# A change to a kernel

A Trainium2 kernel in raw Bass. Each change is traced through the code before it is run; then its result is given, and at the end why.

## The inputs

From the reference program:

~~~python
D_MODEL = 1024
BATCH = 1
SEQ = 512
DEPTH = 2
N_EVEN = (DEPTH + 1) // 2
N_ODD = DEPTH // 2
MIX_WIDTH = D_MODEL
EPS = 1e-6
HG_DIM = 128
HG_WIDTH = MIX_WIDTH // 2
HG_HEADS = HG_WIDTH // HG_DIM
DA_HEAD_DIM = 64
DA_V_DIM = 2 * DA_HEAD_DIM
DA_WIDTH = MIX_WIDTH - HG_WIDTH
DA_HEADS = DA_WIDTH // DA_V_DIM
DA_QK_WIDTH = DA_HEADS * 2 * DA_HEAD_DIM
Q_BLOCK = 128
GLA_HEADS = 4
GLA_DK = MIX_WIDTH // 2 // GLA_HEADS
GLA_DV = MIX_WIDTH // GLA_HEADS
GLA_GATE_RANK = 16
GLA_TAU = 16.0
CHUNK = 64
N_GROUPS = 4
EXPERTS_PER_GROUP = 4
N_EXPERTS = N_GROUPS * EXPERTS_PER_GROUP
TOP_K = 2
D_EXPERT = D_MODEL // 2
EVEN_SIZES = (HG_WIDTH, HG_WIDTH, HG_WIDTH, HG_WIDTH, DA_QK_WIDTH, DA_QK_WIDTH, DA_WIDTH)
EVEN_IN = 3584
ODD_SIZES = (GLA_HEADS * GLA_DK, GLA_HEADS * GLA_DK, GLA_HEADS * GLA_DV, MIX_WIDTH, GLA_GATE_RANK)
ODD_IN = 3088
kernel_name = 'hybrid_hgrn2_diffattn_gla_hmoe'
~~~

The reference program's inputs, by name, type and shape:

~~~text
x: float32 [1, 512, 1024]
attn_norm: float32 [2, 1024]
ffn_norm: float32 [2, 1024]
even_w_in: float32 [1, 1024, 3584]
even_w_out: float32 [1, 1024, 1024]
hg_lb_logits: float32 [1, 512]
hg_o_norm: float32 [1, 128]
da_q_norm: float32 [1, 64]
da_k_norm: float32 [1, 64]
da_lambda: float32 [1, 4, 64]
da_subln: float32 [1, 128]
odd_w_in: float32 [1, 1024, 3088]
gla_w_alpha: float32 [1, 16, 512]
gla_b_alpha: float32 [1, 512]
gla_o_norm: float32 [1, 256]
odd_w_out: float32 [1, 1024, 1024]
moe_w_group: float32 [2, 1024, 4]
moe_b_group: float32 [2, 4]
moe_w_router: float32 [2, 4, 1024, 4]
moe_b_router: float32 [2, 4, 4]
moe_w_gate: float32 [2, 16, 1024, 512]
moe_w_up: float32 [2, 16, 1024, 512]
moe_w_down: float32 [2, 16, 512, 1024]
~~~

## The kernel

This version passes the check below. Parts that the changes do not touch are left out, as marked.

~~~python
from contextlib import ExitStack
import concourse.bass as bass
from concourse import mybir
F32 = mybir.dt.float32
F32R = mybir.dt.float32r
I32 = mybir.dt.int32
U8 = mybir.dt.uint8
ALU = mybir.AluOpType
ACT = mybir.ActivationFunctionType
AX = mybir.AxisListType.X
P = 128
EPS = 1e-6
NEG = -1e30
class PsumBanks:
    def __init__(self, full, free):
        self.full, self.free = full, free
        self.count = [0] * 8
        self.last = [None] * 8
        self.uses = {}
    def plan(self, key, banks):
        s = banks[0]
        before = sorted({self.last[b] for b in banks if self.last[b] is not None})
        self.count[s] += 1
        self.uses[key] = (s, self.count[s], before)
        for b in banks:
            self.last[b] = (s, self.count[s])
    def plan_loop(self, key, banks, rounds):
        s = banks[0]
        self.uses[key] = (s, self.count[s] + 1, [])
        self.count[s] += rounds
        for b in banks:
            self.last[b] = (s, self.count[s])
    def acquire(self, pe, key):
        for s, n in self.uses[key][2]:
            pe.wait_ge(self.free[s], n)
    def acquire_in_loop(self, pe, key, i):
        s, n, _ = self.uses[key]
        pe.wait_ge(self.free[s], i + (n - 1))
    def wait_full(self, eng, key, i=0):
        s, n, _ = self.uses[key]
        eng.wait_ge(self.full[s], i + n)
    def filled(self, key):
        return self.full[self.uses[key][0]]
    def freed(self, key):
        return self.free[self.uses[key][0]]
class Chain:
    def __init__(self, eng, sem):
        self.eng, self.sem, self.n, self.i, self.per = eng, sem, 0, None, 0
    def __call__(self, ins):
        self.n += 1
        ins.then_inc(self.sem, 1)
        if self.i is None:
            self.eng.wait_ge(self.sem, self.n)
        else:
            self.eng.wait_ge(self.sem, self.i * self.per + self.n)
    def enter(self, i, per):
        self.i, self.per, self.start = i, per, self.n
    def leave(self, rounds):
        assert self.n - self.start == self.per
        self.n = self.start + self.per * rounds
        self.i = None
def build(nc, t):
    x_in = t["x"]
    B, T, D = x_in.shape
    NT = T // P
    KD = D // P
    NL = t["attn_norm"].shape[0]
    HW = t["hg_lb_logits"].shape[1]
    NH = 4
    DK = P
    DVS = (t["hg_o_norm"].shape[1], t["gla_o_norm"].shape[1])
    DA_D = t["da_q_norm"].shape[1]
    RANK = t["gla_w_alpha"].shape[1]
    NG, EPG = t["moe_w_group"].shape[2], t["moe_w_router"].shape[3]
    NE = NG * EPG
    NR = NG + NE
    DE = t["moe_w_gate"].shape[3]
    CAP = 96
    NX = (2 * T - 1) // CAP
    NB = NE + NX
    NBC = 32
    NEVER = (NE - 1) * CAP
    FULLS = T // CAP
    GC = 512
    LAM0 = 0.2
    QSCALE = float(DK) ** -0.5
    DASCALE = float(DA_D) ** -0.5
    GATE_SCALE = 1.0 / 16.0
    LEVELS = 7
    assert NG == EPG
    assert (B, NT, KD, NL, HW, DE, NH * DVS[1]) == (1, 4, 8, 2, 512, 512, D) and NB <= NBC
    EVEN = [("dv", 6), ("dq", 4), ("dk", 5), ("f", 1), ("q", 0), ("v", 2), ("g", 3)]
    ODD = [("v", 2), ("q", 0), ("k", 1), ("v2", 3), ("g", 4), ("g2", 5)]
    MIX = [EVEN, ODD]
# ... lines 95 to 135 left out
            def weighted(n):
                return [("gw", *rest[n][1:])] if rest[n][2] in ("g", "g2") else []
# ... lines 138 to 159 left out
    def norm_steps(n):
        u = [("proj", n // 2, MIX[n // 2][0][0], i) for i in range(NT)]
        halves = [("half", *k[1:]) for k in u]
        x, stat, h, hT = ([(kind, n, i) for i in range(NT)] for kind in ("x", "stat", "h", "hT"))
        own = [("split", n // 2, 0, q) for q in range(4)]
        if n == 0:
            return [stat[0], stat[1], h[0], own[0], hT[0], *own[1:], h[1], halves[0], hT[1], stat[2], h[2], u[0], hT[2], stat[3],
                    h[3], u[1], hT[3], u[2], halves[3], u[3]]
        p = [("p", n, i) for i in range(NT)]
        return [x[0], x[1], p[0], own[0], stat[0], h[0], p[1], own[1], hT[0], own[2], own[3], stat[1], halves[0], h[1],
                x[2], p[2], hT[1], stat[2], u[0], h[2], x[3], p[3], hT[2], stat[3], u[1], h[3], hT[3], u[2],
                halves[3], u[3]]
    sums = [[("x", 0), ("x", 1), ("p", 0), ("p", 1), ("x", 2), ("p", 2), ("x", 3), ("p", 3)],
            [("x", 0), ("x", 1), ("x", 2), ("p", 0), ("p", 1), ("x", 3), ("p", 2), ("p", 3)]]
    def x_count(l, kind, i):
        if kind == "wo":
            return 4 * NT * l + i + 1
        upto = sums[l][:sums[l].index((kind, i)) + 1]
        return 4 * NT * l + NT + sum(2 if k == "x" else 1 for k, _ in upto)
# ... lines 179 to 181 left out
        def next_group(s):
            g = names.index(s[2]) if s[0] == "proj" else len(names) + s[2]
            return [("split", l, g + 1, q) for q in range(4)] if g < len(names) + 1 else [()] * 4
# ... lines 185 to 191 left out
    STEPS = [with_splits(l, norm_steps(2 * l) + mixer_steps(l)) for l in range(NL)]
    NBK = [NH * dv // GC for dv in DVS]
    ctx = ExitStack()
    with ctx:
# ... lines 196 to 198 left out
        def at(name, shape, dt, offset):
            return nc.alloc_sbuf_tensor_at(name, shape, dt, offset=offset)
        def size_of(shape, dt):
            n = 1 if dt == U8 else 4
            for s in shape[1:]:
                n *= s
            return n + (-n % 64)
        def sb(name, shape, dt=F32):
            o = cursor[0]
            cursor[0] += size_of(shape, dt)
            return at(name, shape, dt, o)
        def sem(name):
            return ctx.enter_context(nc.semaphore(name))
        x = sb("x_sb", [P, NT, D])
        KB = 1024
# ... lines 214 to 217 left out
        PIECES = 6
# ... lines 219 to 225 left out
        iota_f = sb("iota_free", [P, P])
# ... lines 227 to 260 left out
        def ar(name, kb, shape, dt=F32):
            return at(name, shape, dt, arena + kb * KB)
# ... lines 263 to 265 left out
        Q, K, C = ar("Q", 48, [P, NH, T]), ar("K", 56, [P, NH, T]), ar("C", 64, [P, NH, T])
        keT = ar("keT", 64, [P, NT - 1, NH * P])
        G = ar("G", 72, [P, NT, D])
# ... lines 269 to 274 left out
        AT = ar("AT", 96, [P, NT, NH, P])
        S = [[ar(f"S{l}_{i}", kb, [P, NH, DVS[l]]) for i, kb in enumerate(kbs)]
             for l, kbs in enumerate(((104, 106, 108), (104, 108, 88)))]
        QE = Q[:].rearrange("p h n -> p (h n)")
        ii, jj, xx, m1_, m2_ = (at(name, [P, P], I32, arena + 104 * KB + 4 * P * n) for n, name in enumerate(
            ("iota_i", "iota_j", "iota_x", "mask_1", "mask_2")))
        lbt = at("lb_tmp", [P, 2, NH], F32, arena + 104 * KB + 4 * P * 5)
        assert arena + 112 * KB <= nc.sbuf_usable_end
        def wgtT(par):
            return G[:, par, 0:GC]
        def stag(par):
            return G[:, 2 + par, 0:GC]
        xg = ar("xg", 16, [P, D])
        xgTh, xgTl = ar("xgT_high", 20, [P, 2, KD, CAP], F32R), ar("xgT_low", 26, [P, 2, KD, CAP], F32R)
        xgT = ar("xgT", 20, [P, KD, CAP])
        whi = ar("weight_high", 64, [P, 2, KD, GC], F32R)
        yg = [at(f"yg{k}", [P, D], F32, o) for k, o in enumerate(
            [arena + (48 + 4 * k) * KB for k in range(4)] + [ring + 48 * KB, ring + 52 * KB, arena + 68 * KB, arena + 72 * KB])]
        y_last = ar("y_last", 64, [P, D])
        yb = at("yb", [P, D], F32, ring + 48 * KB)
        ex = at("ex", [P, DE], F32, ring + 52 * KB)
        act = at("act", [P, DE], F32, ring + 54 * KB)
        cursor[0] = arena + 96 * KB
        actT = at("actT", [P, DE // P, CAP], F32, cursor[0])
        actTh = sb("actT_high", [P, DE // P, CAP], F32R)
        actTl = sb("actT_low", [P, DE // P, CAP], F32R)
        ohj = sb("ohj", [P, 2 * NT, CAP])
        ohb = sb("ohb", [P, 2 * NT, NBC])
        lastT = sb("last_onehot_T", [CAP, T])
        idx = sb("idx", [CAP, NBC], I32)
        idxcol = sb("idxcol", [CAP, 1], I32)
        rt = {}
        for name, shape in dict(
            L=[NT, NR], ge=[NT * (NG + 1), NG, NG], dif=[NT * (NG + 1), NG, NG], cnt=[NT * (NG + 1), NG],
            nth=[2, NT, NG + 1, NG], gmax=[NT], eg=[NT, NG], gsum=[NT], m12=[2, NT], e2=[NT], den=[NT],
            wt=[2, NT], OH=[2, NT, NE], tok=[2, NT, NE], M=[NT + 1, NE], R=[NT + 1, NE], rk=[2, NT], nx=[NE], off=[NE],
            q=[NT, NE], j=[NT, NE], b=[NT, NE], tA=[2, NT, NE], bc=[2, NT], jc=[2, NT], jz=[2, NT], sl=[2, NT],
            w_of=[2, NT], w_last=[NT], ein=[16, NE],
            ein2=[16, NE], eidf=[16],
        ).items():
            if name == "ein":
                oh0 = at("first_onehot", [P, NT, CAP], F32, cursor[0])
            rt[name] = sb("r_" + name, [P] + shape)
        slot = sb("slot", [P, 2, NT], I32)
        assert cursor[0] <= nc.sbuf_usable_end
        w_places = [arena + 48 * KB, ring + 16 * KB, ring, ring + 32 * KB, arena + 32 * KB, arena]
        ew = [at(f"expert_w{j}", [P, KD, GC], F32, o) for j, o in enumerate(w_places)]
        ew_lo = [at(f"expert_w_low{j}", [P, KD, GC], F32R, o) for j, o in enumerate(w_places)]
        PS = ctx.enter_context(nc.psum_tensor("PS", [P, 8, GC], F32))
        hbuf = [nc.dram_tensor(f"h_rows{l}", (T, D), F32).ap() for l in range(NL)]
        ybuf = [nc.dram_tensor(f"y_rows{l}", (NB * CAP, D), F32).ap() for l in range(NL)]
# ... lines 326 to 338 left out
        rw_loaded = sem("router_loaded")
        consts = sem("consts_ready")
        masks_ready = sem("masks_ready")
        v_step, a_step = sem("vector_step"), sem("scalar_step")
# ... lines 343 to 378 left out
        def stage_root(what, u):
            return NT + (NT if what == "dk" else 0) + u + 1
        def in_parts(s):
            return s[0] != "xT"
        def unit_bank(s):
            return s[3] % 2 if s[1] == 0 and s[2] in ("dk", "f", "q") else s[3]
# ... lines 385 to 445 left out
        def bank(key):
            return PS[:, bk.uses[key][0], :]
        def wide(key, dv):
            b = bk.uses[key][0]
            return PS[:, b:b + NH * dv // GC, :].rearrange("p a b -> p (a b)")
        def expert_loop(eng, body, link=None):
# ... lines 452 to 465 left out
        SPLITS = 4
        KS = KD // SPLITS
        GATE, DOWN, UP, LAST = 2, 3, 4, 3 * NE - 1
        def place(l, p0, par):
            return (p0 + 3 * par) % 6
        def wait_loaded(eng, l, p0, b, par):
            r = (p0 + 3 * par) // 6
            eng.wait_ge(ew_loaded[place(l, p0, par)], b * 8 + (16 * (8 * l + r + 1) - 8 * par))
        def high_count(l, pos, part):
            return SPLITS * (3 * NE * l + pos) + part + 1
        LOWS = 3 * SPLITS - 1
        def low_count(l, pos, part):
            done = SPLITS * (pos - 2) - (pos - 2) // 3
            return (SPLITS * (3 * NE - 2) - (NE - 1)) * l + done + part + 1
        def parts(l, p0, par, part):
            j = place(l, p0, par)
            r = slice(part * KS, (part + 1) * KS)
            return ew[j][:, r], whi[:, (p0 + par) % 2, r], ew_lo[j][:, r]
        def odd_half(a, e):
            return a.rearrange("p (m two j) -> p m two j", two=2, j=1 << (e - 1))[:, :, 1]
        def piece(g, q):
            n = 4 * g + q
            r = slice(2 * q, 2 * q + 2)
            return n, raw[g % 2][:, r], g_hi[:, n % PIECES], raw_lo[g % 2][:, r]
        def group_k(g, k):
            return g_hi[:, (4 * g + k // 2) % PIECES, k % 2], raw_lo[g % 2][:, k]
        def scaled_count(l, e, p):
            return (2 * LEVELS + 3) * l + (2 * e + p if e else 1)
        block = ctx.enter_context(nc.Block())
        @block.sync
        def _(sp):
            def load_group(n, src):
                if n - 2 in reader:
                    bk.wait_full(sp, reader[n - 2])
                sp.dma_start(raw[n % 2][:], src).then_inc(w_loaded[n % 2], 16)
            def cols(w, c):
                return w[:, c * GC:(c + 1) * GC].rearrange("(k p) n -> p k n", p=P)
            def param(dst, src, s):
                sp.dma_start(dst, src, allow_slow_non_contiguous=True).then_inc(s, 16)
            def load_heads_params():
                param(lb[:, 0:NH], t["hg_lb_logits"][0].rearrange("(h p) -> p h", p=P), par1)
                for half in range(2):
                    param(dqw[half * DA_D:(half + 1) * DA_D, :], t["da_q_norm"].rearrange("a n -> n a"), par1)
                    param(dkw[half * DA_D:(half + 1) * DA_D, :], t["da_k_norm"].rearrange("a n -> n a"), par1)
                param(lamv[:], t["da_lambda"].rearrange("a b n -> a (b n)").broadcast_to([P, 4 * DA_D]), par1)
                param(subw[:], t["da_subln"].broadcast_to([P, DVS[0]]), par1)
                param(onw[:, 0:DVS[0]], t["hg_o_norm"].broadcast_to([P, DVS[0]]), on_loaded)
            def load_router(l):
                param(rw[:, :, 0:NG], t["moe_w_group"][l].rearrange("(k p) g -> p k g", p=P), rw_loaded)
                for g in range(NG):
                    param(rw[:, :, NG + g * EPG:NG + (g + 1) * EPG],
                          t["moe_w_router"][l, g].rearrange("(k p) e -> p k e", p=P), rw_loaded)
                param(nwT[:], t["ffn_norm"][l].rearrange("(k p) -> p k", p=P), rw_loaded)
                param(rb[:, 0:NG], t["moe_b_group"][l:l + 1, :].broadcast_to([P, NG]), rw_loaded)
                param(rb[:, NG:], t["moe_b_router"][l:l + 1].rearrange("a g e -> a (g e)").broadcast_to([P, NE]),
                      rw_loaded)
            def load_late_params(l):
                n = 2 * l + 1
                sp.wait_ge(h_ready, NT * n)
                param(normw[:], t["ffn_norm"][l:l + 1, :].broadcast_to([P, D]), nw_loaded)
                load_router(l)
                if l == 0:
                    param(balpha[:], t["gla_b_alpha"][0].rearrange("(h p) -> p h", p=P), par2)
                    param(walpha[0:RANK, :], t["gla_w_alpha"][0], par2)
                    param(wa[:], t["odd_w_in"][0][:, NH * 2 * DK + 2 * D:].rearrange("(k p) n -> p k n", p=P), par2)
# ... lines 531 to 536 left out
            for l in range(NL):
# ... lines 538 to 547 left out
                def load(name, e, dst, done):
                    src = t["moe_w_" + name][l, bass.ds(e, 1)].rearrange("a (k p) n -> p (a k) n", p=P)
                    if name == "down":
                        dst = dst.rearrange("p (k c) n -> p k (c n)", c=2)
                    sp.dma_start(dst, src).then_inc(done, 16)
                def expert(name, e, p0, par=0):
                    j = place(l, p0, par)
                    load(name, e, ew[j][:], ew_loaded[j])
                def taken(name, b):
                    bk.wait_full(sp, (name, l), b)
                    sp.sem_inc(group_taken, 1)
# ... lines 559 to 571 left out
                def block_loads(b, par, before="down"):
                    taken(before, b - 1 if before == "down" else b)
                    expert("down", b + 1, DOWN + 3, par)
                    taken("up", b)
                    expert("up", b + 2, UP + 3, par)
                    if not (isinstance(b, int) and b == NE - 3):
                        taken("gate", b + 1)
                        expert("gate", b + 3, GATE + 6, par)
# ... lines 580 to 614 left out
        def _(pool):
            pool.memset(ident[:], 0.0).then_inc(consts, 1)
            pool.memset(ones[:], 1.0).then_inc(consts, 1)
            pool.memset(negmask[:], 0.0).then_inc(consts, 1)
            pool.memset(neghalf[:], -0.5).then_inc(consts, 1)
            pool.wait_ge(consts, 4)
            pool.affine_select(out=ident[:], in_=ident[:], compare_op=ALU.not_equal, fill=1.0, base=0,
                               pattern=[[-1, P]], channel_multiplier=1).then_inc(consts, 1)
            pool.affine_select(out=triu[:], in_=ones[:], compare_op=ALU.is_gt, fill=0.0, base=0,
                               pattern=[[1, P]], channel_multiplier=-1).then_inc(consts, 1)
            pool.affine_select(out=negmask[:], in_=negmask[:], compare_op=ALU.is_ge, fill=NEG, base=0,
                               pattern=[[-1, P]], channel_multiplier=1).then_inc(consts, 1)
            pool.iota(iota_f[:], [[1, P]], base=0, channel_multiplier=0,
                      allow_small_or_imprecise_dtypes=True).then_inc(consts, 1)
            pool.iota(tok_id[:], [[P, NT]], base=0, channel_multiplier=1,
                      allow_small_or_imprecise_dtypes=True).then_inc(consts, 1)
            pool.iota(ii[:], [[1, P]], base=0, channel_multiplier=0).then_inc(consts, 1)
            pool.iota(jj[:], [[0, P]], base=0, channel_multiplier=1).then_inc(consts, 1)
            pool.memset(y_last[0:CAP, :], 0.0).then_inc(zero_ready, 1)
            def store_zeros():
                pool.wait_ge(zero_ready, 1)
                for l in range(NL):
                    pool.dma_start(ybuf[l][NEVER:NEVER + CAP, :], y_last[0:CAP, :]).then_inc(zero_stored, 16)
            def gather(l, b, col, n0, done):
                pool.tensor_copy(idxcol[:], idx[:, bass.ds(b, 1)]).then_inc(col, 1)
                pool.wait_ge(col, n0)
                pool.sem_inc(gather_issued, 1)
                pool.indirect_dma_start(xg[0:CAP, :], None, hbuf[l][:], bass.IndirectOffsetOnAxis(idxcol[:], 0)
                                        ).then_inc(done, 16)
            roots = [0]
            def power(dst):
                roots[0] += 1
                pool.wait_ge(mean_ready, roots[0])
                pool.tensor_tensor(dst, dst, neghalf[:, 0:dst.shape[-1]], ALU.pow).then_inc(root_ready, 1)
            def gather_outputs(l, rows):
                for k in range(2 * NT):
                    i, c = divmod(k, 2)
                    if k == 5:
                        bk.wait_full(pool, ("actT", l), NE - 1)
                    pool.indirect_dma_start(yg[k][:], None, ybuf[l][0:rows], bass.IndirectOffsetOnAxis(
                        slot[:, c, i:i + 1], 0)).then_inc(yg_sem[k], 16)
            for l in range(NL):
# ... lines 657 to 670 left out
                def next_rows(b):
                    bk.wait_full(pool, ("xgT", l), b - 1)
                    gather(l, b, idxcol_ready, b + (l * (NE - 2) - 1), gathered)
                def up_low(b, par):
                    w, hi, lo = parts(l, UP, par, SPLITS - 1)
                    pool.wait_ge(w_hi, b * (3 * SPLITS) + high_count(l, UP, SPLITS - 1))
                    pool.tensor_tensor(lo, w, hi.bitcast(F32), ALU.subtract).then_inc(w_lo_pool, 1)
                next_rows(2)
                next_rows(3)
# ... lines 680 to 702 left out
        def _(sc):
# ... lines 704 to 706 left out
            def take_etmp():
                if etmp_uses[0]:
                    sc.wait_ge(etmp_free, etmp_uses[0])
                etmp_uses[0] += 1
            def param(dst, src, s):
                sc.dma_start(dst, src, allow_slow_non_contiguous=True).then_inc(s, 16)
            def load_norm(n):
                if n:
                    sc.wait_ge(h_ready, NT * n)
                w = t["attn_norm"] if n % 2 == 0 else t["ffn_norm"]
                param(normw[:], w[n // 2:n // 2 + 1, :].broadcast_to([P, D]), nw_loaded)
            def row_stat(n, i):
                if etmp_uses[0]:
                    sc.wait_ge(etmp_free, etmp_uses[0])
                act_(etmp[:].rearrange("p a b -> p (a b)"), x[:, i], ACT.Square,
                     accum_out=xss[:, i:i + 1]).then_inc(sq_done, 1)
                sc.wait_ge(sq_done, NT * n + i + 1)
            def head_norm(key, dv, copy=None):
                nbk = NH * dv // GC
                z = PS[:, bk.uses[key][0]:bk.uses[key][0] + nbk, :]
                bk.wait_full(sc, key)
                take_etmp()
                if copy is not None:
                    link(act_(copy.unsqueeze(1), z, ACT.Copy))
                    link(act_(etmp[:, 0:nbk], z, ACT.Square))
                    sc.sem_inc(e_ready, 1)
                    sc.sem_inc(bk.freed(key), 1)
                else:
                    act_(etmp[:, 0:nbk], z, ACT.Square).then_inc(e_ready, 1)
            load_norm(0)
            for l in range(NL):
                def high(p0, b=0, par=0, which=range(SPLITS)):
                    wait_loaded(sc, l, p0, b, par)
                    for part in which:
                        w, hi, _ = parts(l, p0, par, part)
                        act_(hi, w, ACT.Copy).then_inc(w_hi, 1)
                for s in STEPS[l]:
                    kind = s[0]
# ... lines 745 to 750 left out
                    elif kind == "split":
# ... lines 752 to 761 left out
                        if g and q >= 2:
                            sc.wait_ge(piece_done, 2 * (g - 1) + q - 1)
                        act_(hi, w, ACT.Copy).then_inc(g_hi_ready, 1)
                    elif kind == "alpha":
                        sc.wait_ge(par2, 16 * 3)
                        act_(wah[:], wa[:], ACT.Copy).then_inc(wa_ready, 1)
                    elif kind == "stat":
                        _, n, i = s
# ... lines 770 to 774 left out
                    elif kind in ("hT", "oT", "xT"):
                        i = s[2]
                        cols = slice(i * P, (i + 1) * P)
                        if in_parts(s):
                            for g in range(2):
                                bk.wait_full(sc, (*s, g))
                                act_(hTh[:, 4 * g:4 * g + 4, cols], bank((*s, g)).rearrange("p (k n) -> p k n", k=4),
                                     ACT.Copy).then_inc(hTh_ready, 1)
                        else:
                            key = (*s, 0)
# ... lines 785 to 849 left out
                    elif kind == "da":
# ... lines 851 to 855 left out
                        if 0 <= j < NT * NH:
                            n = (j // NH + 1) * P
                            key = ("wT", j)
                            bk.wait_full(sc, key)
                            link(act_(wgtT(j % 2)[:, 0:n], bank(key)[:, 0:n], ACT.Copy))
                            sc.sem_inc(wT_ready, 1)
                            sc.sem_inc(bk.freed(key), 1)
                        if i < NT * NH:
# ... lines 864 to 868 left out
                            for c in range(2):
                                link(act_(prob[:, i % 2, c, 0:n], PS[:, s0 + c, 0:n], ACT.Exp, scale=DASCALE,
                                          bias=nb[:, i % 2, c:c + 1], accum_out=sm[:, i % 2, c:c + 1]))
                            sc.sem_inc(p_ready, 1)
# ... lines 873 to 880 left out
                def rows_T(b, par):
                    key = ("xgT", l)
                    bk.wait_full(sc, key, b)
                    act_(xgTh[:, par].rearrange("p (g k) n -> p g (k n)", g=2), PS[:, 4:6, 0:4 * CAP], ACT.Copy).then_inc(xgTh_ready, 1)
                def silu(b):
                    bk.wait_full(sc, ("gate", l), b)
                    if l or not isinstance(b, int) or b:
                        sc.wait_ge(act_ready, b + l * NE)
                    link(act_(ex[0:CAP], bank(("gate", l))[0:CAP], ACT.Silu))
                    sc.sem_inc(ex_ready, 1)
                    sc.sem_inc(bk.freed(("gate", l)), 1)
                def block_act(b, par):
                    is_int = isinstance(b, int)
                    last = is_int and b == NE - 1
                    if not last:
                        bk.wait_full(sc, ("up", l), b)
                        high(DOWN, b, par)
                    key = ("actT", l)
                    bk.wait_full(sc, key, b)
                    act_(actTh[:].rearrange("p k n -> p (k n)"), bank(key)[:, 0:4 * CAP], ACT.Copy
                         ).then_inc(actTh_ready, 1)
                    if not last:
                        silu(b + 1)
                        high(UP, b, par)
                    if not (is_int and b >= NE - 2):
                        rows_T(b + 2, par)
                        bk.wait_full(sc, ("down", l), b)
                        high(GATE + 3, b, par)
                    key = ("down", l)
                    if last:
                        bk.wait_full(sc, key, b)
                        for c in range(2):
                            link(act_(y_last[0:CAP, c * GC:(c + 1) * GC], PS[0:CAP, 2 + c], ACT.Copy))
                            sc.sem_inc(y_ready, 1)
                        sc.sem_inc(bk.freed(key), 1)
                        return
                    if l or not is_int or b:
                        sc.wait_ge(y_stored, b * 16 + 16 * l * (NE - 1))
                    bk.wait_full(sc, key, b)
                    link(act_(yb[0:CAP].rearrange("p (c n) -> p c n", c=2), PS[0:CAP, 2:4], ACT.Copy))
                    sc.sem_inc(bk.freed(key), 1)
                    sc.dma_start(ybuf[l][bass.ds(b * CAP, CAP), :], yb[0:CAP, :]).then_inc(y_stored, 16)
                    if is_int and b == NE - 2:
                        high(LAST)
                rows_T(0, 0)
                silu(0)
                high(GATE, which=range(0, 2))
                rows_T(1, 1)
                high(GATE, which=range(2, SPLITS))
                key = ("lastT", l)
                bk.wait_full(sc, key)
                link(act_(lastT[:], bank(key)[0:CAP], ACT.Copy))
                sc.sem_inc(bk.freed(key), 1)
                expert_loop(sc, block_act, link)
                sc.wait_ge(eid_ready, l + 1)
                more = sc.value_load(eid[0:1, 15:16], min_val=0, max_val=NX)
                with sc.If(more > 0):
                    sc.wait_ge(y_stored, 16 * (NE - 1) * (l + 1))
                    with sc.Fori(0, NX) as b:
                        sc.wait_ge(ov_pe[l], b * 4 + 2)
                        for g in range(2):
                            ins = act_(xgT[:, 4 * g:4 * g + 4], PS[:, 4 + g, 0:4 * CAP].rearrange(
                                "p (k n) -> p k n", k=4), ACT.Copy)
                        ins.then_inc(ov_act[l], 1)
                        sc.wait_ge(ov_pe[l], b * 4 + 3)
                        act_(ex[0:CAP], PS[0:CAP, 0, :], ACT.Silu).then_inc(ov_act[l], 1)
                        sc.wait_ge(ov_pe[l], b * 4 + 4)
                        act_(actT[:].rearrange("p k n -> p (k n)"), PS[:, 6, 0:4 * CAP], ACT.Copy
                             ).then_inc(ov_act[l], 1)
                        sc.wait_ge(ov_pe[l], b * 4 + 5)
                        act_(yb[0:CAP, :].rearrange("p (c n) -> p c n", c=2), PS[0:CAP, 2:4, :], ACT.Copy
                             ).then_inc(ov_y[l], 1)
                        sc.wait_ge(ov_y[l], b + 1)
# ... lines 954 to 958 left out
        def _(pe):
            pe.wait_ge(consts, 11)
            n_st = 0
            def three(out, pairs, first, final):
                (ah, al), (bh, bl) = pairs
                pe.matmul(out, ah, bh, start=first, stop=False)
                pe.matmul(out, ah, bl, start=False, stop=False)
                return pe.matmul(out, al, bh, start=False, stop=final)
            def rows_of_last(l, i):
                key = ("P", l, i)
                if i == 0:
                    pe.wait_ge(bk.freed(("lastT", l)), bk.uses[("lastT", l)][1])
                bk.acquire(pe, key)
                for c in range(2):
                    if i == 0:
                        pe.wait_ge(y_ready, 2 * l + c + 1)
                    ins = pe.matmul(PS[:, bk.uses[key][0] + c], lastT[:, i * P:(i + 1) * P],
                                    y_last[0:CAP, c * GC:(c + 1) * GC], start=True, stop=True)
                ins.then_inc(bk.filled(key), 1)
            for l in range(NL):
# ... lines 979 to 1181 left out
                M = rt["M"]
# ... lines 1183 to 1190 left out
                for c in range(KD):
                    for i in range(NT):
                        ins = pe.matmul(PS[:, 4 + c // 4, c % 4 * CAP:(c % 4 + 1) * CAP], h[:, i, c * P:(c + 1) * P],
                                        oh0[:, i], start=i == 0, stop=i == NT - 1)
                ins.then_inc(bk.filled(key), 1)
# ... lines 1196 to 1203 left out
                def wait_low(pos, b, part):
                    if pos < 2:
                        pe.wait_ge(w_lo_first, SPLITS * (2 * l + pos) + part + 1)
                    else:
                        if pos == UP and part == SPLITS - 1:
                            pe.wait_ge(w_lo_pool, b + (l * (NE - 1) + 1))
                        else:
                            pe.wait_ge(w_lo, b * LOWS + low_count(l, pos, part))
                def rows_T(b):
                    key = ("xgT", l)
                    pe.wait_ge(gathered, b * 16 + 16 * l * (NE - 1))
                    bk.acquire_in_loop(pe, key, b)
                    for c in range(KD):
                        ins = pe.transpose(PS[:, 4 + c // 4, c % 4 * CAP:(c % 4 + 1) * CAP],
                                           xg[0:CAP, c * P:(c + 1) * P], ident[0:CAP, 0:CAP])
                    ins.then_inc(bk.filled(key), 1)
                def act_T(b):
                    key = ("actT", l)
                    pe.wait_ge(act_ready, b + (l * NE + 1))
                    bk.acquire_in_loop(pe, key, b)
                    for c in range(DE // P):
                        ins = pe.transpose(bank(key)[:, c * CAP:(c + 1) * CAP], act[0:CAP, c * P:(c + 1) * P],
                                           ident[0:CAP, 0:CAP])
                    ins.then_inc(bk.filled(key), 1)
                def into(name, b, par, p0, b0, par0, midway=None):
                    key = (name, l)
                    hi, lo = whi[:, (p0 + par0) % 2], ew_lo[place(l, p0, par0)]
                    bk.acquire_in_loop(pe, key, b)
                    for k in range(KD):
                        if k % KS == 0:
                            wait_low(p0, b0, k // KS)
                        if k == KD // 2 and midway:
                            midway()
                        ins = three(bank(key)[0:CAP], ((xgTh[:, par, k], xgTl[:, par, k]),
                                                       (hi[:, k], lo[:, k])), k == 0, k == KD - 1)
                    ins.then_inc(bk.filled(key), 1)
                def block_pe(b, par):
                    is_int = isinstance(b, int)
                    last = is_int and b == NE - 1
                    if last:
                        act_T(b)
                    else:
                        pe.wait_ge(xgT_ready, b + (l * NE + 2))
                        into("gate", b + 1, 1 - par, GATE, b, par, lambda: act_T(b))
                    if not (is_int and b >= NE - 2):
                        rows_T(b + 2)
                    p0, b0, par0 = (LAST, 0, 0) if last else (DOWN, b, par)
                    hi, lo = whi[:, (p0 + par0) % 2], ew_lo[place(l, p0, par0)]
                    pe.wait_ge(actT_ready, b + (l * NE + 1))
                    key = ("down", l)
                    bk.acquire_in_loop(pe, key, b)
                    for k in range(DE // P):
                        wait_low(p0, b0, k)
                        for c in range(2):
                            ins = three(PS[0:CAP, 2 + c], ((actTh[:, k], actTl[:, k]),
                                                           (hi[:, 2 * k + c], lo[:, 2 * k + c])),
                                        k == 0, k == DE // P - 1)
                    ins.then_inc(bk.filled(key), 1)
                    if not last:
                        into("up", b + 1, 1 - par, UP, b, par)
                pe.wait_ge(xgT_ready, l * NE + 1)
                into("gate", 0, 0, 0, 0, 0)
                into("up", 0, 0, 1, 0, 0, lambda: rows_T(1))
                key = ("lastT", l)
                pe.wait_ge(last_ready, l + 1)
                bk.acquire(pe, key)
                for i in range(NT):
                    ins = pe.transpose(bank(key)[0:CAP, i * P:(i + 1) * P], ohj[:, i], ident[:])
                ins.then_inc(bk.filled(key), 1)
                expert_loop(pe, block_pe)
                pe.wait_ge(eid_ready, l + 1)
                more = pe.value_load(eid[0:1, 15:16], min_val=0, max_val=NX)
                with pe.If(more > 0):
                    pe.wait_ge(bk.freed(("down", l)), bk.uses[("down", l)][1] + NE - 1)
                    pe.wait_ge(ov_oh[l], 4 * NT)
                    for k in range(2 * NT):
                        ins = pe.matmul(PS[0:CAP, 0, 0:NBC], ohj[:, k], ohb[:, k], start=k == 0, stop=k == 2 * NT - 1)
                    ins.then_inc(ov_pe[l], 1)
                    with pe.Fori(0, NX) as b:
                        pe.wait_ge(ov_gathered[l], b * 16 + 16)
                        for c in range(KD):
                            ins = pe.transpose(PS[:, 4 + c // 4, c % 4 * CAP:(c % 4 + 1) * CAP],
                                               xg[0:CAP, c * P:(c + 1) * P], ident[0:CAP, 0:CAP])
                        ins.then_inc(ov_pe[l], 1)
                        pe.wait_ge(ov_act[l], b * 4 + 1)
                        pe.wait_ge(ov_loaded[l], b * 48 + 48)
                        for g in range(2):
                            for k in range(KD):
                                ins = pe.matmul(PS[0:CAP, g, :], xgT[:, k], ew[g][:, k, :], start=k == 0,
                                                stop=k == KD - 1)
                        ins.then_inc(ov_pe[l], 1)
                        pe.wait_ge(ov_ve[l], b + 1)
                        for c in range(DE // P):
                            ins = pe.transpose(PS[:, 6, c * CAP:(c + 1) * CAP], act[0:CAP, c * P:(c + 1) * P],
                                               ident[0:CAP, 0:CAP])
                        ins.then_inc(ov_pe[l], 1)
# ... lines 1300 to 1310 left out
        def _(ve):
# ... lines 1312 to 1315 left out
            def wait_e():
                e_uses[0] += 1
                ve.wait_ge(e_ready, e_uses[0])
            def rsqrt(dst, sums, n):
                roots[0] += 1
                ts(dst, sums, 1.0 / n, EPS, ALU.mult, ALU.add).then_inc(mean_ready, 1)
                ve.wait_ge(root_ready, roots[0])
# ... lines 1323 to 1339 left out
            def constants():
# ... lines 1341 to 1356 left out
                link(ts(subw[:], subw[:], 1.0 - LAM0, None, ALU.mult))
                ve.wait_ge(consts, 11)
                link(tt(xx[:], ii[:], jj[:], ALU.bitwise_xor))
                link(tt(m1_[:], ii[:], jj[:], ALU.is_gt))
# ... lines 1361 to 1369 left out
            def add_gathered(l, i):
                for c in range(2):
                    k = 2 * i + c
                    ve.wait_ge(yg_sem[k], 16 * (l + 1))
                    if c:
                        ve.wait_ge(x_new, x_count(l, "x", i) - 1)
                    stt(x[:, i], yg[k][:], rt["wt"][:, c, i:i + 1], x[:, i], ALU.mult, ALU.add).then_inc(x_new, 1)
            def add_last(l, i):
                key = ("P", l, i)
                bk.wait_full(ve, key)
                ve.wait_ge(x_new, x_count(l, "x", i))
                xs = x[:, i].rearrange("p (c n) -> p c n", c=2)
                b = bk.uses[key][0]
                link(stt(xs, PS[:, b:b + 2], rt["w_last"][:, i:i + 1], xs, ALU.mult, ALU.add))
                ve.sem_inc(x_new, 1)
                ve.sem_inc(bk.freed(key), 1)
            for l in range(NL):
                def first_low(pos, which):
                    for part in which:
                        w, hi, lo = parts(l, pos, 0, part)
                        ve.wait_ge(w_hi, high_count(l, pos, part))
                        tt(lo, w, hi.bitcast(F32), ALU.subtract).then_inc(w_lo_first, 1)
                for s in STEPS[l]:
                    kind = s[0]
# ... lines 1394 to 1430 left out
                    elif kind == "split":
                        g = first_group[l] + s[2]
                        n, w, hi, lo = piece(g, s[3])
                        ve.wait_ge(g_hi_ready, n + 1)
                        tt(lo, w, hi.bitcast(F32), ALU.subtract).then_inc(g_lo_ready, 1)
                    elif kind == "alpha":
                        ve.wait_ge(wa_ready, 1)
                        tt(wal[:], wa[:], wah[:].bitcast(F32), ALU.subtract).then_inc(wa_ready, 1)
                        ve.wait_ge(par2, 16 * 3)
                        bk.wait_full(ve, s)
# ... lines 1441 to 1548 left out
                    elif kind == "da":
# ... lines 1550 to 1564 left out
                        if 0 <= i < NT * NH:
# ... lines 1566 to 1569 left out
                            p0, p1 = (prob[:, i % 2, c, 0:n] for c in range(2))
                            stt(p0, p1, rs[:, i, 1:2], p0, ALU.mult, ALU.add).then_inc(wgt_ready, 1)
                        i -= 2
                        if i >= 0 and i % NH == NH - 1:
# ... lines 1574 to 1627 left out
                for c in range(2):
# ... lines 1629 to 1631 left out
                    ve.sem_inc(oh_ready, 1)
                def low(p0, b=0, par=0, which=range(SPLITS)):
                    for part in which:
                        w, hi, lo = parts(l, p0, par, part)
                        ve.wait_ge(w_hi, b * (3 * SPLITS) + high_count(l, p0, part))
                        tt(lo, w, hi.bitcast(F32), ALU.subtract).then_inc(w_lo, 1)
                def rows_T(b, par):
                    key = ("xgT", l)
                    ve.wait_ge(xgTh_ready, b + (l * NE + 1))
                    def halves_of(a):
                        return a.rearrange("p (g k) n -> p g (k n)", g=2)
                    link(tt(halves_of(xgTl[:, par]), PS[:, 4:6, 0:4 * CAP], halves_of(xgTh[:, par].bitcast(F32)),
                            ALU.subtract))
                    ve.sem_inc(xgT_ready, 1)
                    ve.sem_inc(bk.freed(key), 1)
                def times_up(b):
                    ve.wait_ge(ex_ready, b + (l * NE + 1))
                    if l or not isinstance(b, int) or b:
                        s_, n_, _ = bk.uses[("actT", l)]
                        ve.wait_ge(bk.full[s_], b + (n_ - 1))
                    bk.wait_full(ve, ("up", l), b)
                    link(tt(act[0:CAP], bank(("up", l))[0:CAP], ex[0:CAP], ALU.mult))
                    ve.sem_inc(act_ready, 1)
                    ve.sem_inc(bk.freed(("up", l)), 1)
                def slots():
                    for of, by in (("bc", "b"), ("jc", "j")):
                        link(tt(r["tA"], r["OH"], r[by].unsqueeze(1).broadcast_to(both), ALU.mult))
                        link(red(r[of], r["tA"], AX, ALU.add))
                    link(stt(r["jz"], r["bc"], float(NE - 1), r["jc"], ALU.not_equal, ALU.mult))
                    link(stt(r["sl"], r["bc"], float(CAP), r["jz"], ALU.mult, ALU.add))
                    link(cp(slot[:], r["sl"]))
                def further():
                    it8 = iota_f[:, 0:16].unsqueeze(2).broadcast_to([P, 16, NE])
                    off8 = r["off"].unsqueeze(1).broadcast_to([P, 16, NE])
                    nx8 = r["nx"].unsqueeze(1).broadcast_to([P, 16, NE])
                    link(tt(r["ein"], it8, off8, ALU.subtract))
                    link(tt(r["ein2"], r["ein"], nx8, ALU.is_lt))
                    link(stt(r["ein2"], r["ein"], 0.0, r["ein2"], ALU.is_ge, ALU.mult))
                    link(tt(r["ein2"], r["ein2"], iota_f[:, 0:NE].unsqueeze(1).broadcast_to([P, 16, NE]), ALU.mult))
                    link(red(r["eidf"], r["ein2"], AX, ALU.add))
                    link(red(r["eidf"][:, 15:16], r["nx"], AX, ALU.add))
                    link(cp(eid[:], r["eidf"]))
                    ve.sem_inc(eid_ready, 1)
                def block_ve(b, par):
                    is_int = isinstance(b, int)
                    last = is_int and b == NE - 1
                    if not last:
                        low(DOWN, b, par, range(SPLITS - 1))
                    key = ("actT", l)
                    ve.wait_ge(actTh_ready, b + (l * NE + 1))
                    link(tt(actTl[:].rearrange("p k n -> p (k n)"), bank(key)[:, 0:4 * CAP],
                            actTh[:].rearrange("p k n -> p (k n)").bitcast(F32), ALU.subtract))
                    ve.sem_inc(actT_ready, 1)
                    ve.sem_inc(bk.freed(key), 1)
                    if not last:
                        low(DOWN, b, par, range(SPLITS - 1, SPLITS))
                        low(UP, b, par, range(SPLITS - 1))
                    if not (is_int and b >= NE - 2):
                        rows_T(b + 2, par)
                        low(GATE + 3, b, par)
                    if is_int and b == NE - 2:
                        low(LAST, which=range(SPLITS - 1))
                    if not last:
                        times_up(b + 1)
                    if is_int and b == NE - 2:
                        low(LAST, which=range(SPLITS - 1, SPLITS))
                    if is_int and b == 0:
                        slots()
                    if is_int and b == NE - 3:
                        further()
# ... lines 1702 to 1713 left out
                link(ve.tensor_tensor_scan(r["off"], ones[:, 0:NE], r["nx"], 0.0, ALU.mult, ALU.add))
                link(tt(r["off"], r["off"], r["nx"], ALU.subtract))
                rows_T(0, 0)
                key = ("idx", l)
# ... lines 1718 to 1741 left out
                with ve.If(more > 0):
                    for k in range(2 * NT):
                        c, i = divmod(k, NT)
                        ts(ohj[:, k], iota_f[:, 0:CAP], r["jc"][:, c, i:i + 1], None, ALU.is_equal).then_inc(ov_oh[l], 1)
                        ts(ohb[:, k], iota_f[:, 0:NBC], r["bc"][:, c, i:i + 1], tok_id[:, i:i + 1],
                           ALU.is_equal, ALU.mult).then_inc(ov_oh[l], 1)
                    ve.wait_ge(ov_pe[l], 1)
                    cp(idx[:], PS[0:CAP, 0, 0:NBC]).then_inc(ov_idx[l], 1)
                    with ve.Fori(0, NX) as b:
                        ve.wait_ge(ov_act[l], b * 4 + 2)
                        ve.wait_ge(ov_pe[l], b * 4 + 3)
                        tt(act[0:CAP], PS[0:CAP, 1, :], ex[0:CAP], ALU.mult).then_inc(ov_ve[l], 1)
            for kind, i in sums[NL - 1]:
                (add_gathered if kind == "x" else add_last)(NL - 1, i)
_INS = ['x', 'attn_norm', 'ffn_norm', 'even_w_in', 'even_w_out', 'hg_lb_logits', 'hg_o_norm', 'da_q_norm',
        'da_k_norm', 'da_lambda', 'da_subln', 'odd_w_in', 'gla_w_alpha', 'gla_b_alpha', 'gla_o_norm', 'odd_w_out',
        'moe_w_group', 'moe_b_group', 'moe_w_router', 'moe_b_router', 'moe_w_gate', 'moe_w_up', 'moe_w_down']
def kernel(**inputs):
# ... lines 1760 to 1765 left out
    for name in _INS:
        a = _np.ascontiguousarray(inputs[name])
        arrays[f"in_{name}"] = a
        t[name] = nc.dram_tensor(f"in_{name}", a.shape, _mybir.dt.from_np(a.dtype), kind="ExternalInput").ap()
    t["out"] = nc.dram_tensor("out_x", inputs["x"].shape, _mybir.dt.float32, kind="ExternalOutput").ap()
# ... lines 1771 to 1774 left out
~~~

## The check

Each version is built for the chip and then run in the instruction-level simulator with its race detector on. The run must end, and the outputs must be finite and agree with the reference within bounds. A version can fail by a data race, a semaphore race, a deadlock, NaN or inf, wrong values, a read of memory that it has not written, or a refusal by the build. The simulator fills memory that was never written with NaN and refuses most reads of bytes that still belong to an earlier tile.

## Change 1, to the kernel above

~~~diff
--- before.py
+++ after.py
@@ -296,8 +296,9 @@
         act = at("act", [P, DE], F32, ring + 54 * KB)
         cursor[0] = arena + 96 * KB
         actT = at("actT", [P, DE // P, CAP], F32, cursor[0])
-        actTh = sb("actT_high", [P, DE // P, CAP], F32R)
-        actTl = sb("actT_low", [P, DE // P, CAP], F32R)
+        ACT_N = DE // P * CAP
+        actTh = sb("actT_high", [P, DE // P * CAP + P - CAP], F32R)
+        actTl = sb("actT_low", [P, DE // P * CAP + P - CAP], F32R)
         ohj = sb("ohj", [P, 2 * NT, CAP])
         ohb = sb("ohb", [P, 2 * NT, NBC])
         lastT = sb("last_onehot_T", [CAP, T])
@@ -897,7 +898,7 @@
                         high(DOWN, b, par)
                     key = ("actT", l)
                     bk.wait_full(sc, key, b)
-                    act_(actTh[:].rearrange("p k n -> p (k n)"), bank(key)[:, 0:4 * CAP], ACT.Copy
+                    act_(actTh[:, 0:ACT_N], bank(key)[:, 0:4 * CAP], ACT.Copy
                          ).then_inc(actTh_ready, 1)
                     if not last:
                         silu(b + 1)
@@ -922,6 +923,10 @@
                     sc.dma_start(ybuf[l][bass.ds(b * CAP, CAP), :], yb[0:CAP, :]).then_inc(y_stored, 16)
                     if is_int and b == NE - 2:
                         high(LAST)
+                if l == 0:
+                    sc.wait_ge(consts, 11)
+                for a in (actTh, actTl):
+                    act_(a[:, ACT_N:], iota_f[:, 0:P - CAP], ACT.Copy)
                 rows_T(0, 0)
                 silu(0)
                 high(GATE, which=range(0, 2))
@@ -1229,13 +1234,14 @@
                     key = (name, l)
                     hi, lo = whi[:, (p0 + par0) % 2], ew_lo[place(l, p0, par0)]
                     bk.acquire_in_loop(pe, key, b)
-                    for k in range(KD):
-                        if k % KS == 0:
-                            wait_low(p0, b0, k // KS)
-                        if k == KD // 2 and midway:
+                    for n, k in enumerate((*range(KD - 2), KD - 1, KD - 2)):
+                        if n % KS == 0:
+                            wait_low(p0, b0, n // KS)
+                        if n == KD // 2 and midway:
                             midway()
-                        ins = three(bank(key)[0:CAP], ((xgTh[:, par, k], xgTl[:, par, k]),
-                                                       (hi[:, k], lo[:, k])), k == 0, k == KD - 1)
+                        wide = P if k < KD - 1 else CAP
+                        rows = [a[:, par].rearrange("p k n -> p (k n)")[:, k * CAP:k * CAP + wide] for a in (xgTh, xgTl)]
+                        ins = three(bank(key)[0:wide], (rows, (hi[:, k], lo[:, k])), n == 0, n == KD - 1)
                     ins.then_inc(bk.filled(key), 1)
                 def block_pe(b, par):
                     is_int = isinstance(b, int)
@@ -1254,9 +1260,9 @@
                     bk.acquire_in_loop(pe, key, b)
                     for k in range(DE // P):
                         wait_low(p0, b0, k)
+                        rows = [a[:, k * CAP:k * CAP + P] for a in (actTh, actTl)]
                         for c in range(2):
-                            ins = three(PS[0:CAP, 2 + c], ((actTh[:, k], actTl[:, k]),
-                                                           (hi[:, 2 * k + c], lo[:, 2 * k + c])),
+                            ins = three(PS[:, 2 + c], (rows, (hi[:, 2 * k + c], lo[:, 2 * k + c])),
                                         k == 0, k == DE // P - 1)
                     ins.then_inc(bk.filled(key), 1)
                     if not last:
@@ -1679,8 +1685,7 @@
                         low(DOWN, b, par, range(SPLITS - 1))
                     key = ("actT", l)
                     ve.wait_ge(actTh_ready, b + (l * NE + 1))
-                    link(tt(actTl[:].rearrange("p k n -> p (k n)"), bank(key)[:, 0:4 * CAP],
-                            actTh[:].rearrange("p k n -> p (k n)").bitcast(F32), ALU.subtract))
+                    link(tt(actTl[:, 0:ACT_N], bank(key)[:, 0:4 * CAP], actTh[:, 0:ACT_N].bitcast(F32), ALU.subtract))
                     ve.sem_inc(actT_ready, 1)
                     ve.sem_inc(bk.freed(key), 1)
                     if not last:
~~~

### Trace

1. The diff, hunk by hunk.
- Allocation: `actTh` and `actTl` change from [P, 4, 96] to flat [P, 416]; `ACT_N` = 384; every later `sb` tensor shifts.
- Scalar `block_act`: the high copy writes `actTh[:, 0:ACT_N]`.
- Scalar, before `rows_T(0, 0)`: a wait `consts >= 11` for l = 0, then two copies of `iota_f[:, 0:32]` into `actTh[:, 384:]` and `actTl[:, 384:]`, with no increment.
- PE `into`: k order 0..5, 7, 6; stationary operands 128 columns wide (96 for k = 7); output `bank(key)[0:wide]`; start and stop follow n.
- PE down matmuls: stationary `a[:, k*96 : k*96+128]` of `actTh`/`actTl`; output `PS[:, 2 + c]` on 128 partitions.
- Vector `block_ve`: the low part is written to `actTl[:, 0:ACT_N]`.

2. Space. Each tensor goes from 384·4 = 1536 to 416·4 = 1664 bytes, both multiples of 64. Total growth is 256 bytes per partition. `actT` at `arena + 96 KB` (1536 bytes) still lies inside `actTh`. The pads sit at 96 KiB + 1536..1664 and 96 KiB + 3200..3328.

3. Do the PE waits in `into` still match the reordered k? KS = 2. For n = 0, 2, 4, k equals n, and `wait_low` covers parts 0, 1, 2. At n = 6, k = 7, the wait covers part 3, which is `slice(6, 8)`, so both k = 7 and k = 6 are covered. `midway()` fires at n = 4, where k = 4, the same position as before.

4. Do the widened reads of `xgTh`/`xgTl` leave the written region? One parity holds 8·96 = 768 columns. k = 0 reads 0..128, k = 3 reads 288..416, k = 6 reads 576..704, k = 7 reads 672..768. All stay inside the parity. Scalar `rows_T` writes all of `xgTh[:, par]`, vector `rows_T` writes all of `xgTl[:, par]` and then does `ve.sem_inc(xgT_ready, 1)` after `link`. PE waits on `xgT_ready` before the gate call, and the up call for the same block follows on PE. The other parity is never touched.

5. PSUM accumulation in `into`. n = 0 has `start=True` over 128 partitions, which clears the bits in four quadrants. k = 7 adds to partitions 0..95 only, three whole quadrants. n = 7 (k = 6) carries stop on 128 partitions. Partitions 0..95 receive all eight k terms. Partitions 96..127 hold finite cross terms, and `silu` and `times_up` read only `[0:CAP]`. The banks are the same, so `acquire_in_loop` guards them as a whole bank.

6. Down matmuls. k = 0 reads columns 0..128, k = 2 reads 192..320, and k = 3 reads 288..416, which includes the pad 384..416. Banks 2 and 3 each get their own start at k = 0. Readers take `PS[0:CAP, 2:4]` and `PS[0:CAP, 2 + c]`. The values in rows 0..95 are unchanged. The pad is a new read whose only writers under these names are the two new copies.

7. Legality of the new copies. They are ScalarE copies from fp32 SBUF into F32R SBUF, shape [128, 32], the operand kinds of `act_(hi, w, ACT.Copy)`. The pool posts 4 memsets, 3 selects and 4 iotas on `consts`, 11 in all, so `sc.wait_ge(consts, 11)` covers the completion of `iota_f`. The matmuls have 128 or 96 stationary columns and 512 output columns, one bank each.

8. Is the pad write ordered before the PE read of the pad? PE reads it after `pe.wait_ge(actT_ready, b + (l * NE + 1))`, value 1 for l = 0, b = 0. Vector raises that after `ve.wait_ge(actTh_ready, ...)`, raised by the scalar copy into `actTh[:, 0:ACT_N]`. The pad copies carry no `then_inc`. Between them and that copy, scalar runs `rows_T(0, 0)` with `.then_inc(xgTh_ready, 1)` and `silu(0)`, whose `link` waits on its own completion. The Trainium skill, "PSUM — Partial Sum Buffer", states that the ScalarE queue is strict FIFO and that an attached increment fires on completion of its instruction. It does not state that an earlier instruction's writes have landed by then. The order therefore rests on later scalar increments on the same engine, several links deep. This is a possible race, not a certain one.

9. Is the pad write ordered after earlier users of those bytes? `AT = ar("AT", 96, [P, NT, NH, P])` covers 96..104 KiB, 8 KiB, and both pads fall inside `AT[:, 0]` and `AT[:, 1]` (1536..1664 and 3200..3328, with 2048 bytes per i). In the old code the first scalar write there came after `bk.wait_full(sc, ("actT", l), b)`, which follows all earlier PE work. The new copies stand before `rows_T(0, 0)`, so even `bk.wait_full(sc, ("xgT", l), 0)` comes after them. Their only printed wait is on `consts`.

10. What precedes the copies on scalar is the `STEPS[l]` loop and lines 873 to 880, which are left out; the PE readers of `AT` (lines 979 to 1181) are left out too. The printed step kinds `("hT", "oT", "xT")` make scalar wait with `bk.wait_full` on PE transposes. Matmuls complete in program order, so a wait on an "oT" or "xT" bank covers earlier PE reads of `AT`, since the mixer output that is transposed depends on them. If those steps close the list, the hazard is closed; the printed lines support that but do not show the list.

11. Layer 1 rewrites the pad. Earlier PE reads of the pad in layer 0 end with down block 15. Scalar waited for that with `bk.wait_full(sc, key, b)` under `if last:`, value for b = 15, so write-after-read is ordered. The layer 1 mixer may overwrite the pad under the name `AT`, and the copies run again for l = 1, so the bytes belong to `actTh`/`actTl` again before the read. The overflow path writes `actT`, bytes 0..1536 only, and does not reach the pad.

12. Neighbours on scalar. The two copies write disjoint tensors and read only `iota_f`. `rows_T(0, 0)` writes `xgTh` at 20 KiB. The copy into `actTh[:, 0:384]` and the vector write to `actTl[:, 0:384]` are disjoint from the pads. No wait or increment was removed, so all counts hold.

13. Shifted tensors. `ohj`, `ohb`, `lastT`, `idx`, `idxcol` and `rt` move by 256 bytes. `ohj` begins at 96 KiB + 3328 and still lies over `AT` and `S`. Writers and waits for these tensors are unchanged, and the regions they alias are the same mixer tensors.

14. Weighing. No fault is certain. Arithmetic, bounds and semaphore counts check out. The riskiest new access is the PE read of the pad at k = 3. It is closed by the chain `actTh_ready`, then `pe.wait_ge(actT_ready, ...)`, behind `link(act_(ex[0:CAP], ...))` on the same in-order engine. Second is the early pad write over `AT`, which depends on unprinted scalar waits. Either would show as a data race. The forecast is a pass, with a race as the main alternative.

Verdict before the run: it passes the check (chance of passing: 66 in 100).

### Result

The version passed the check. It also gave the right result on a Trainium2 chip.

## Why change 1 passed

A near version read memory that it had not written, or went out of bounds:

~~~text
RuntimeError: Attempt to read data for sbuf tensor actT_high_146 (id: 103) accessed memory that's potentially conflicting with
  - AT_115 (line 200, 
~~~

From that version to this one:

~~~diff
--- before.py
+++ after.py
@@ -924,4 +924,8 @@
                     if is_int and b == NE - 2:
                         high(LAST)
+                if l == 0:
+                    sc.wait_ge(consts, 11)
+                for a in (actTh, actTl):
+                    act_(a[:, ACT_N:], iota_f[:, 0:P - CAP], ACT.Copy)
                 rows_T(0, 0)
                 silu(0)
~~~

The riskiest new access is the down matmul at k = 3: `a[:, k * CAP:k * CAP + P]` reads columns 288..416 of `actTh` and `actTl`, while the scalar copy and the vector subtract write only `[:, 0:ACT_N]`, columns 0..384. Columns 384..416 lie at 96 KiB + 1536..1664 and 96 KiB + 3200..3328, inside `AT`, which spans 96..104 KiB.

The rule comes from the check and the message, not from a skill page: most reads are refused where the bytes still belong to an earlier tensor. The near version lacks the pad copies, and its message names `actT_high_146` against `AT_115`; the read is likely that k = 3 matmul.

The line that prevents it is `act_(a[:, ACT_N:], iota_f[:, 0:P - CAP], ACT.Copy)`, run in each layer, since the layer 1 mixer may write `AT` again (the lines that write `AT` are left out). `sc.wait_ge(consts, 11)` covers `iota_f`. Before the change `actTh[:, k]` was 96 columns wide, all written.

The pad copies carry no increment. PE reads behind `actT_ready`, which follows `actTh_ready`, raised by a later scalar copy; the race detector accepted that order. Pad columns feed only output partitions 96..127, and the readers take `[0:CAP]`, so stale pad bytes would likely not alter results on a chip (not run). The chip run of this version gave the right result.

The trace in hindsight. Step 6 decided it: the pad 384..416 is read at k = 3 and written only by the two new copies, and step 9 named `AT` as the earlier owner, as the near version's message shows. Two sentences of the trace are false, though neither bears on the outcome. Step 9 puts the old code's first scalar write there behind the `actT` wait, but no printed scalar write touched the pad bytes (they were part of `actTl` and `ohj`), and over `AT` the scalar copy into `lastT`, then at 96 KiB + 7168..9216, comes earlier, before the expert loop. Step 13 says that `ohj` lies over `AT` and `S`, but at 96 KiB + 3328..6400 it lies, of these two, over `AT` only, since no `S` tensor has bytes between 96 and 104 KiB. The pass settles, for the race detector, the doubts of step 8 (pad write without increment before the PE read) and step 9 (early write over `AT`). One right chip run is evidence for those orders, not proof. Step 10 rested on left-out lines, the step list and the PE readers of `AT`, and said so. Step 11's remark on the layer 1 mixer and step 13's unchanged waits also rested on left-out lines.

To carry over. When a matmul operand is widened past the columns its producers write, check that the extra columns are written under the same tensor name before the first read, and again after each reuse of those bytes by an aliased tensor, even where the extra output partitions are never read.
